# A change to a kernel

A Trainium2 kernel in raw Bass. Each change is traced through the code before it is run; then its result is given, and at the end why.

## The inputs

From the reference program:

~~~python
D_MODEL = 1024
BATCH = 1
SEQ = 512
DEPTH = 2
EPS = 1e-6
MLSTM_HEADS = 4
MLSTM_HEAD_DIM = 128
MLSTM_WIDTH = MLSTM_HEADS * MLSTM_HEAD_DIM
MLSTM_CHUNK = 128
CONV_GROUPS = 4
CONV_CH = D_MODEL // 2
CONV_K = 3
IN0_WIDTH = 4 * MLSTM_WIDTH + 2 * MLSTM_HEADS + 3 * CONV_CH
MIX0_WIDTH = MLSTM_WIDTH + CONV_CH
SB_HEADS = 16
SB_HEAD_DIM = D_MODEL // SB_HEADS
SB_BLOCK = 128
PEER_HEADS = 8
PEER_NKEYS = 128
PEER_EXPERTS = PEER_NKEYS * PEER_NKEYS
PEER_QDIM = 256
PEER_HALF = PEER_QDIM // 2
PEER_TOPK = 16
PEER_TOKEN_BLOCK = 128
kernel_name = "hybrid_mlstm_conv_stickbreak_peer"
_drawn_inputs = setup_inputs
def setup_inputs(seed: int = 0) -> dict:
    key = jax.random.key(seed)
    ks = iter(jax.random.split(key, 40))
    nrm = lambda shape, s: jax.random.normal(next(ks), shape, jnp.float32) * s
    gain = lambda n: 1.0 + 0.02 * jax.random.normal(next(ks), (n,), jnp.float32)
    D = D_MODEL
    inp = {}
    inp["x"] = nrm((BATCH, SEQ, D), 1.0)
    inp["c"] = nrm((BATCH, D), 1.0)
    inp["l0_ada_w"] = nrm((D, 6 * D), 0.2 * D ** -0.5)
    inp["l0_ada_b"] = nrm((6 * D,), 0.01)
    inp["l0_norm_mix"] = gain(D)
    inp["l0_w_in"] = nrm((D, IN0_WIDTH), D ** -0.5)
    inp["l0_b_igate"] = nrm((MLSTM_HEADS,), 0.5)
    inp["l0_b_fgate"] = jnp.linspace(3.0, 6.0, MLSTM_HEADS, dtype=jnp.float32) + nrm((MLSTM_HEADS,), 0.1)
    inp["l0_conv_w"] = nrm((CONV_K, CONV_CH), CONV_K ** -0.5)
    inp["l0_mlstm_norm"] = gain(MLSTM_WIDTH)
    inp["l0_w_out"] = nrm((MIX0_WIDTH, D), MIX0_WIDTH ** -0.5)
    inp["l0_norm_ffn"] = gain(D)
    inp["l0_peer_wq"] = nrm((D, PEER_HEADS * PEER_QDIM), D ** -0.5)
    inp["l0_peer_k1"] = nrm((PEER_NKEYS, PEER_HALF), PEER_HALF ** -0.5)
    inp["l0_peer_k2"] = nrm((PEER_NKEYS, PEER_HALF), PEER_HALF ** -0.5)
    inp["l0_peer_u"] = nrm((PEER_EXPERTS, D), D ** -0.5)
    inp["l0_peer_v"] = nrm((PEER_EXPERTS, D), PEER_HEADS ** -0.5)
    inp["l1_ada_w"] = nrm((D, 6 * D), 0.2 * D ** -0.5)
    inp["l1_ada_b"] = nrm((6 * D,), 0.01)
    inp["l1_norm_mix"] = gain(D)
    inp["l1_w_qkv"] = nrm((D, 3 * D), D ** -0.5)
    inp["l1_q_norm"] = gain(SB_HEAD_DIM)
    inp["l1_k_norm"] = gain(SB_HEAD_DIM)
    inp["l1_w_out"] = nrm((D, D), D ** -0.5)
    inp["l1_norm_ffn"] = gain(D)
    inp["l1_peer_wq"] = nrm((D, PEER_HEADS * PEER_QDIM), D ** -0.5)
    inp["l1_peer_k1"] = nrm((PEER_NKEYS, PEER_HALF), PEER_HALF ** -0.5)
    inp["l1_peer_k2"] = nrm((PEER_NKEYS, PEER_HALF), PEER_HALF ** -0.5)
    inp["l1_peer_u"] = nrm((PEER_EXPERTS, D), D ** -0.5)
    inp["l1_peer_v"] = nrm((PEER_EXPERTS, D), PEER_HEADS ** -0.5)
    return inp
def setup_inputs(seed=0):
    import zlib
    import numpy as np
    out = dict(_drawn_inputs(seed))
    spreads = {}
    factors = {'l0_b_igate': 43.312,
     'l0_mlstm_norm': 2.868,
     'l1_ada_b': 2.75,
     'l1_norm_mix': 3.281,
     'l1_q_norm': 6.577,
     'l1_k_norm': 6.454,
     'l1_norm_ffn': 10.156}
    for name, (base, spread) in spreads.items():
        noise = np.random.default_rng([zlib.crc32(name.encode()), seed]).standard_normal(out[name].shape)
        drawn = base * np.exp(spread * noise) if base else spread * noise
        out[name] = __import__('jax').numpy.asarray(drawn.astype(out[name].dtype))
    for name, factor in factors.items():
        out[name] = (out[name] * factor).astype(out[name].dtype)
    return out
~~~

## The kernel

This version passes the check below. Parts that the changes do not touch are left out, as marked.

~~~python
from contextlib import ExitStack
import concourse.bass as bass
from concourse import mybir
F32 = mybir.dt.float32
F32R = mybir.dt.float32r
BF16 = mybir.dt.bfloat16
U32 = mybir.dt.uint32
ALU = mybir.AluOpType
ACT = mybir.ActivationFunctionType
AX_X = mybir.AxisListType.X
ds = bass.ds
P = 128
SEQ = 512
D = 1024
DC = D // P
# ... lines 16 to 18 left out
SB_HEADS = 16
HD = D // SB_HEADS
# ... lines 21 to 25 left out
A_RING = 4
# ... lines 27 to 30 left out
DENSE_T = SEQ - FETCHED
DENSE_C = DENSE_T // P
# ... lines 33 to 63 left out
N_PAIRS = sum((end - first) * w for first, end, w in PAIRS)
PAIR_FROM = [sum((min(a, end) - min(a, first)) * w for first, end, w in PAIRS) for a in range(TOPK)]
# ... lines 66 to 74 left out
IN0 = 0
OUT0 = IN0 + N_IN
# ... lines 77 to 86 left out
RING = 4
LEAD = 3
ADA = 6 * DC
# ... lines 90 to 99 left out
NORMS = ("n0", "f0", "n1", "f1")
NORM_COUNTS = {"sq": DC, "acc": DC, "var": 1, "std": 1, "diag": 2, "rstd": 1, "y": DC, "hi": DC, "lo": DC}
BY_VECTOR = {"n0": 0, "f0": DC - 1, "n1": DC // 2, "f1": DC - 1}
SHIFT = {"n0": (0, 0), "f0": (0, 3 * DC), "n1": (1, 0), "f1": (1, 3 * DC)}
def counted(layer):
    return {name: n * layer for name, n in COUNTS.items()}
def normed(tag, name):
    return NORMS.index(tag) * NORM_COUNTS[name]
OUT_DOTS, V_DOTS, QKV_DOTS = 6, 18, 12
V_COL = OUT_DOTS
QKV_COL = V_COL + V_DOTS
# ... lines 111 to 117 stand in the diff
    return EVAC[:t + 1].count(kind)
def build(nc, stream, x_t, c, ada, ada_b, gains, gate_b, conv_w, mnorm, keys, qk_norm, u0, v0, u1, v1, out_t):
    ctx = ExitStack()
    base = -(-nc.sbuf_base // 64) * 64
    limit = nc.sbuf_usable_end
    place = [base]
    def sb(name, shape, dt=F32):
        size = mybir.dt.size(dt)
        for n in shape[1:]:
            size *= n
        t = nc.alloc_sbuf_tensor_at(name, shape, dt, offset=place[0])
        place[0] += -(-size // 64) * 64
        assert place[0] <= limit, (name, place[0], limit)
        return t
    ident = sb("ident", [P, P])
    identb = sb("identb", [P, P], BF16)
    ones = sb("ones", [P, P])
    mean = sb("mean", [P, 1])
    ones_r = sb("ones_r", [P, P], F32R)
# ... lines 137 to 139 left out
    halfones = sb("halfones", [P, P])
    negtri = sb("negtri", [P, P])
# ... lines 142 to 145 left out
    mod = sb("mod", [P, 2, ADA])
    adab = sb("adab", [P, 2, ADA])
    gain = sb("gain", [P, 4, DC])
    scol = sb("scol", [P, 4, DC])
    g1p = sb("g1p", [P, 4, DC])
    gateb = sb("gateb", [HEADS, 2])
    convw = sb("convw", [P, HEADS, 3])
    mnormc = sb("mnormc", [P, HEADS])
    qkn = sb("qkn", [P, 2])
# ... lines 155 to 160 stand in the diff
    raw = sb("raw", [P, RING, D])
    w_hi = sb("w_hi", [P, RING, D], F32R)
    w_lo = sb("w_lo", [P, RING, D], F32R)
    xT = sb("xT", [P, DC, SEQ])
    h_hi_at = place[0]
    h_hi = sb("h_hi", [P, DC, SEQ], F32R)
    h_lo_at = place[0]
    h_lo = sb("h_lo", [P, DC, SEQ], F32R)
    arena = place[0]
    KB = 1024
    ada_first = sb("ada_first", [P, DC, 2, D])
# ... lines 172 to 201 left out
    ada_more = sb("ada_more", [P, 2, D])
# ... lines 203 to 213 left out
    av = sb("av", [P, CH, D])
# ... lines 215 to 230 left out
    ada_out = sb("ada_out", [P, ADA_SPARE, D])
    place[0] = arena + 64 * KB
    ada_mid = sb("ada_mid", [P, ADA_SPARE, D])
# ... lines 234 to 264 left out
    h_rows = sb("h_rows", [P, D])
# ... lines 266 to 268 left out
    u_rows = sb("u_rows", [P, U_ROWS, D])
    assert place[0] <= limit - 4 * DENSE_T * 4 - (limit % 64)
    place[0] = arena
    y_rows = sb("y_rows", [P, DENSE_C, D])
# ... lines 273 to 285 left out
    v_rows = sb("v_rows", [P, V_ROWS, D])
    place[0] = h_hi_at
    fetched = sb("fetched", [P, D])
# ... lines 289 to 291 left out
    banks = ctx.enter_context(nc.psum_tensor("banks", [P, RING, SEQ], F32))
    bank = [banks[:, i, :] for i in range(RING)]
    gbank = [ctx.enter_context(nc.psum_tensor(f"gbank{i}", [P, QUAD, 2, NKEYS], F32)) for i in range(2)]
    misc = [gbank[i // 2][:, 2 * (i % 2):2 * (i % 2) + 2].rearrange("p t n e -> p (t n e)") for i in range(4)]
    keys_at = bank[2][:, 0:NKEYS]
    high_part = bank[2][:, NKEYS:]
    posf = gbank[1][:].rearrange("p (n t) m e -> p n (t m e)", n=2)
    sums = [[misc[2], misc[3]], [bank[2], bank[3]], [bank[0], bank[1]]]
    def square_sums_of(tag):
        return bank[3] if tag == "n1" else misc[0]
    sems = {}
    def S(name):
        if name not in sems:
            sems[name] = ctx.enter_context(nc.semaphore(name))
        return sems[name]
    landed = [S(f"landed{i}") for i in range(RING)]
    split_hi, split_lo, tile_done = S("split_hi"), S("split_lo"), S("tile_done")
# ... lines 309 to 313 left out
    def zq(h, j, n):
        b = (bank, misc)[h % 2][min(j, 2)]
        return b[:, 0:P] if j == 3 else b[:, n * P:]
    def obank(h):
        return (bank, misc)[h % 2][3]
    together = (1, 2, 4, 4)
    block = ctx.enter_context(nc.Block())
    @block.sync
    def _(sp_):
# ... lines 323 to 333 stand in the diff
                          ).then_inc(landed[t % RING], 16)
        def loads(first, end):
            rounds = (end - first) // RING
            with sp_.Fori(0, rounds) as i:
                for t in range(first, first + RING):
                    load_after(t, i * RING)
            for t in range(first + rounds * RING, end):
                load_after(t)
        def load_unit(layer, u):
            past = counted(layer)
            if u >= 2:
                sp_.wait_ge(S("acted"), past["acted"] + UNIT * (u - 1))
            own = ds((u * UNIT - KEPT) % NKEYS, UNIT)
            sp_.dma_start(gates[:, u % 2, :, :, :], g_dram[layer].rearrange("b p e t -> p b e t")[
                :, :, own, :]).then_inc(S(f"unit{u % 2}"), 16)
            if u * UNIT >= KEPT:
                if u == 2:
                    for s in range(4):
                        sp_.wait_ge(S(f"gel_stored{s}"), past["gel_stored"] + 16 * (NKEYS // 4 - 1))
                sp_.dma_start(gin[:, u % 2, :, :], gel_dram[layer].rearrange("e p t -> p e t")[
                    :, own, :]).then_inc(S(f"unit{u % 2}"), 16)
        done = RING
        for layer in range(2):
            past, v0_ = counted(layer), DENSE[layer] + NKEYS
            loads(done, DENSE[layer] + FIRST_UNIT_AT + UNIT_LEAD)
            for s in range(2):
                sp_.wait_ge(S(f"stored{s}"), past[f"stored{s}"] + 16 * PIECES * ((STORED + 1 - s) // 2))
            for s in range(4):
                sp_.wait_ge(S(f"gel_stored{s}"), past["gel_stored"] + 16 * (2 * UNIT // 4))
# ... lines 363 to 370 left out
        sp_.wait_ge(S("out_stored"), 16 * DC)
    @block.gpsimd
    def _(pool):
        def link(ins, n=[0]):
            n[0] += 1
            ins.then_inc(S("pool_link"), 1)
            pool.wait_ge(S("pool_link"), n[0])
        for dst, src in ((adab, ada_b), (gain, gains), (gateb, gate_b), (convw, conv_w), (mnormc, mnorm),
                         (keysT, keys), (qkn, qk_norm)):
            pool.dma_start(dst[:], src).then_inc(S("small_landed"), 16)
        for t, v in ((ident, 0.0), (identb, 0.0), (ones, 1.0), (mean, 1.0 / D), (halfones, 1.0), (negtri, -1.0),
                     (masked, MASKED), (causal, 1.0), (rowsel, 0.0)):
            last = pool.memset(t[:], v)
        link(last)
        for t in (ident, identb):
            pool.affine_select(out=t[:], in_=t[:], compare_op=ALU.not_equal, fill=1.0, base=0,
                               pattern=[[-1, P]], channel_multiplier=1)
        pool.affine_select(out=rowsel[:], in_=rowsel[:], compare_op=ALU.not_equal, fill=1.0, base=0,
                           pattern=[[-1, HEADS], [0, P]], channel_multiplier=1)
        for t in (negtri, masked):
# ... lines 391 to 394 left out
        pool.affine_select(out=halfones[:, 0:HD], in_=halfones[:, 0:HD], compare_op=ALU.is_ge, fill=0.0,
                           base=HD - 1, pattern=[[0, HD]], channel_multiplier=-1)
        pool.affine_select(out=halfones[:, HD:], in_=halfones[:, HD:], compare_op=ALU.is_ge, fill=0.0,
                           base=-HD, pattern=[[0, HD]], channel_multiplier=1)
        pool.iota(iota[:], [[1, P]], base=0, channel_multiplier=0,
                  allow_small_or_imprecise_dtypes=True).then_inc(S("const_ready"), 1)
        def low(t, off=0):
            s = t % RING
            pool.wait_ge(split_hi, t + 1 + off)
            pool.tensor_tensor(w_lo[:, s, :], raw[:, s, :], w_hi[:, s, :].bitcast(F32),
                               ALU.subtract).then_inc(split_lo, 1)
        def lows(first, end):
            wait(pool, split_lo, first)
            rounds = (end - first) // RING
            with pool.Fori(0, rounds) as i:
                for t in range(first, first + RING):
                    low(t, i * RING)
            for t in range(first + rounds * RING, end):
# ... lines 413 to 425 left out
        def peer(layer):
# ... lines 427 to 437 left out
            pool.wait_ge(tile_done, DENSE[layer] + NKEYS)
            for j in range(PICKS):
                v_fetch(layer, j)
                dotted = dot_beside(j - V_ROWS)
                if dotted is not None and dotted + U_ROWS - 1 < PICKS:
# ... lines 443 to 448 left out
    def _(act):
        def high(t, off=0):
            if t >= N_TILES:
                return
            s = t % RING
            act.wait_ge(landed[s], 16 * (t // RING + 1) + off * (16 // RING))
            wait(act, tile_done, t - RING + 1 + off)
            act.activation(w_hi[:, s, :], raw[:, s, :], ACT.Copy).then_inc(split_hi, 1)
        def link(ins, n=[0]):
            n[0] += 1
            ins.then_inc(S("act_link"), 1)
            act.wait_ge(S("act_link"), n[0])
        def square(tag, k, x_ready):
# ... lines 462 to 470 stand in the diff
            act.dma_start((ada_w, ada_more)[b // 2][:, b % 2, :], ada[2 * DC + n]).then_inc(S(f"ada{b}"), 16)
        def v_ada_load(i):
            act.wait_ge(S("ada_used"), 4 * DC + V_COL + max(i - 1, 0))
            act.dma_start(ada_w[:, i % 2, :], ada[6 * DC + V_COL + i]).then_inc(S(f"ada{i % 2}"), 16)
        def spare_load(tile, col, first, i):
            if i >= ADA_SPARE:
# ... lines 477 to 490 stand in the diff
            act.activation(root_mean[:], root_mean[:], ACT.Sqrt).then_inc(S("norm_std"), 1)
            for k in range(DC):
                act.wait_ge(S("norm_y"), normed(tag, "y") + k + 1)
                act.activation(h_hi[:, k, :], hw[:, k, :], ACT.Identity, bias=mod[:, l, part + k:part + k + 1]
                               ).then_inc(S("norm_hi"), 1)
        norm("n0")
# ... lines 497 to 514 left out
        def head_work(h, step):
            if step == 0:
                act.wait_ge(S("v_tp"), h + 1)
                act.activation(v_nat[:, :, 0:P], misc[3][:].rearrange("p (c n) -> p c n", c=CH),
                               ACT.Copy).then_inc(S("v_nat"), 1)
# ... lines 520 to 529 left out
        def conv_high(k):
            act.wait_ge(S("conv"), k + 1)
            act.activation(h_hi[:, HEADS + k, :], chT[:, k, :], ACT.Copy).then_inc(S("conv_hi"), 1)
        for m in range(N_IN):
            t = IN0 + m
            if m:
                high(t + LEAD)
            act.wait_ge(tile_done, t + 1)
            if m == N_IN - 1:
                conv_high(0)
            b = bank[t % RING]
            e = emptied_sem["a"]
            which, k = divmod(m - 1, 4)
            if m == 0:
                act.activation(li[:], b[0:HEADS, :].rearrange("p (c n) -> p c n", c=CH), ACT.Copy)
                act.activation(lf[:], b[32:32 + HEADS, :].rearrange("p (c n) -> p c n", c=CH), ACT.Copy
                               ).then_inc(e, 1)
            elif which == 0:
                act.activation(qT[:, k, :], b[:], ACT.Copy, scale=float(P) ** -0.5).then_inc(e, 1)
            elif which == 6:
                act.activation(oT[:, k, :], b[:], ACT.Sigmoid).then_inc(e, 1)
            else:
                act.activation((kT, vT, cbT, ccT, chT)[which - 1][:, k, :], b[:], ACT.Copy).then_inc(e, 1)
# ... lines 553 to 556 left out
            if m == ADA_FROM - 1:
                act.wait_ge(S("norm_lo"), normed("n0", "lo") + DC)
# ... lines 559 to 563 left out
        def mixed(h):
            act.wait_ge(S("mix"), h + 1)
            act.activation(h_hi[:, h, :], qT[:, h, :], ACT.Copy).then_inc(S("mix_hi"), 1)
        high(OUT0 + LEAD)
# ... lines 568 to 573 left out
        def projected_out(layer):
            for m in range(N_OUT):
                t = OUTP[layer] + m
                if m or layer:
                    high(t + LEAD)
                square(f"f{layer}", m, (emptied_sem["d"], emptied("d", t)))
# ... lines 580 to 586 left out
        def peer(layer):
            past = counted(layer)
            norm(f"f{layer}")
            def scores_out(m):
                act.wait_ge(S("scores"), past["scores"] + m + 1)
                act.activation(sc[:, m, :, :], misc[m % 2][:].rearrange("p (c n) -> p c n", c=CH),
                               ACT.Copy).then_inc(S("sc"), 1)
            for m in range(N_WQ):
                t = WQ[layer] + m
                high(t + LEAD)
                act.wait_ge(tile_done, t + 1)
                wait(act, S("scores"), past["scores"] + m - 1)
                act.activation(qs[:, m % 2, :], bank[t % RING][:], ACT.Copy
# ... lines 600 to 605 left out
            def u_tile(n, off=0, quads=()):
                t, s = t0 + n, n % 4
                high(t + LEAD, off)
                for q in quads:
                    gates_high(q)
                act.wait_ge(tile_done, t + 1 + off)
                wait(act, stored[s], past["gel_stored"] + 16 * (n // 4) + off * 4)
                act.activation(gel[:, s, :], bank[t % 2][:, 0:DENSE_T], ACT.Gelu).then_inc(emptied_sem["a"], 1)
# ... lines 614 to 626 left out
            first = 16
# ... lines 628 to 637 left out
            for n in range(2):
                act.activation(exT[:, n, :], misc[n][:, 0:DENSE_T], ACT.Copy).then_inc(S("exT"), 1)
            act.activation(gate_hi, misc[2][:, 0:DENSE_T], ACT.Copy).then_inc(S("exT"), 1)
            act.activation(keys_at, iota[:], ACT.Copy).then_inc(S("exT"), 1)
            act.wait_ge(S("exT"), past["exT"] + 3)
            act.activation(high_part, gate_hi.bitcast(F32), ACT.Copy).then_inc(S("exT"), 1)
# ... lines 644 to 651 left out
            def gates_high(q):
# ... lines 653 to 656 left out
                act.activation(stage[:, b % 2, :, o:o + QUAD], gbank[q % 2][:, :, 0].rearrange("p t e -> p e t"),
                               ACT.Copy).then_inc(S("g_hi"), 1)
# ... lines 659 to 663 left out
            def a_high(n, off=0):
                x = gel[:, n % 4, :] if n < KEPT else gin[:, n // UNIT % 2, n % UNIT, :]
                act.wait_ge(S("product"), past["product"] + n + 1 + off)
                act.activation(a_hi[:, n % A_RING, :], x, ACT.Copy).then_inc(S("a_hi"), 1)
# ... lines 668 to 695 left out
            def summed(c):
                if c < DENSE_C - 1:
                    act.wait_ge(S("acc"), past["acc"] + c + 1)
                else:
                    act.wait_ge(tile_done, t0 + 2 * NKEYS)
            for c in range(DENSE_C):
                summed(c)
                act.activation(y_rows[:, c, 0:SEQ], sums[c][0][:], ACT.Copy).then_inc(S("y_rows"), 1)
            if layer == 0:
                for k in range(DC):
                    square("n1", k, (emptied_sem["d"], emptied("d", t0 + 2 * NKEYS - DC + k)))
# ... lines 707 to 710 left out
        act.activation(negones_r[:], ones[:], ACT.Copy, scale=-1.0).then_inc(S("neg"), 1)
        act.activation(half_r[:], halfones[:], ACT.Copy).then_inc(S("half_r"), 1)
# ... lines 713 to 715 left out
        def v_out(k):
            act.wait_ge(S("av_tp"), k + 1)
            act.activation(av[:, :, k * P:(k + 1) * P], misc[k % 2][:].rearrange("p (c n) -> p c n", c=CH),
                           ACT.Copy).then_inc(S("av_out"), 1)
        for m in range(N_QKV):
            t = QKV1 + m
            high(t + LEAD)
            act.wait_ge(tile_done, t + 1)
            if m < 2 * DC:
# ... lines 725 to 727 left out
                act.activation(qf[:, m % 2, :], bank[t % RING][:], ACT.Copy
                               ).then_inc(emptied_sem["a"], 1)
            else:
# ... lines 731 to 733 left out
                act.activation(qf[:, m % 2, :], bank[t % RING][:], ACT.Copy
# ... lines 735 to 753 left out
        def stick_highs(h):
            wait(act, S("logw"), CH * h)
            for j in range(CH):
                act.wait_ge(S("sp"), CH * h + j + 1)
                act.activation(sp_hi[:, j, j * P:], sp[:, h % 2, j, j * P:], ACT.Copy
# ... lines 759 to 764 left out
        def mixed(h):
            o = HD * (h % 2)
            act.wait_ge(S("att_out"), h + 1)
            act.activation(h_hi[o:o + HD, h // 2, :], obank(h)[o:o + HD, :], ACT.Copy
# ... lines 769 to 782 left out
        for m in range(DC):
            act.wait_ge(emptied_sem["d"], emptied("d", N_TILES - 1) - DC + m + 1)
            act.dma_start(out_t[:, m, :], xT[:, m, :]).then_inc(S("out_stored"), 16)
    @block.tensor
    def _(pe):
        def tile(t, hi, lo, off=0, ready=None, width=SEQ, more=None):
            b = bank[t % RING]
            pe.wait_ge(split_lo, t + 1 + off)
# ... lines 791 to 793 left out
            for k in range(DC):
                if ready:
                    ready(k)
                wh = w_hi[:, t % RING, k * P:(k + 1) * P]
                wl = w_lo[:, t % RING, k * P:(k + 1) * P]
                out = b[:, 0:width]
                pe.matmul(out, wh, hi(k), start=(k == 0), stop=False)
                pe.matmul(out, wh, lo(k), start=False, stop=False)
                mm = pe.matmul(out, wl, hi(k), start=False, stop=(k == DC - 1))
            if more:
                mm = more(b)
            mm.then_inc(tile_done, 1)
        def h_tile(t, **kw):
            tile(t, lambda k: h_hi[:, k, :], lambda k: h_lo[:, k, :], **kw)
        def u_tile(t, off=0, ready=None):
            pe.wait_ge(split_lo, t + 1 + off)
            pe.wait_ge(emptied_sem["a"], emptied("a", t - 2) + off)
            out = bank[t % 2][:, 0:DENSE_T]
            for k in range(DC):
                if ready:
                    ready(k)
                wh = w_hi[:, t % RING, k * P:(k + 1) * P]
                wl = w_lo[:, t % RING, k * P:(k + 1) * P]
                pe.matmul(out, wh, h_hi[:, k, 0:DENSE_T], start=(k == 0), stop=False)
                pe.matmul(out, wh, h_lo[:, k, 0:DENSE_T], start=False, stop=False)
                mm = pe.matmul(out, wl, h_hi[:, k, 0:DENSE_T], start=False, stop=(k == DC - 1))
            mm.then_inc(tile_done, 1)
        def v_tile(layer, v):
            t = DENSE[layer] + NKEYS + v
            past = counted(layer)
            pe.wait_ge(split_lo, t + 1)
# ... lines 825 to 828 left out
            hi, lo = w_hi[:, t % RING, :], w_lo[:, t % RING, :]
            for c in range(DENSE_C):
                own = slice(c * P, (c + 1) * P)
                ah, al = a_hi[:, v % A_RING, own], a_lo[:, v % A_RING, own]
                for a, w in ((ah, hi), (al, hi), (ah, lo)):
                    for half in range(2):
                        mm = pe.matmul(sums[c][half][:], a, w[:, half * SEQ:(half + 1) * SEQ],
                                       start=(v == 0 and a is ah and w is hi), stop=(v == NKEYS - 1 and w is lo))
                if v == NKEYS - 1 and c < DENSE_C - 1:
                    mm.then_inc(S("acc"), 1)
            mm.then_inc(tile_done, 1)
        def turn_sums(layer):
# ... lines 841 to 843 left out
            for k in range(DC):
                if k >= 4:
                    pe.wait_ge(emptied_sem["d"], emptied("d", DENSE[layer] + 2 * NKEYS - DC + k - 4))
                own = slice(k * P, (k + 1) * P)
                for c in range(CH):
                    rows = y_rows[:, c, own] if c < DENSE_C else fetched[:, own]
                    last = pe.transpose(misc[k % 4][:, c * P:(c + 1) * P], rows, ident[:])
                last.then_inc(S("turned"), 1)
        def norm(tag):
            first, out = BY_VECTOR[tag], square_sums_of(tag)
            if first:
                pe.wait_ge(S("norm_acc"), normed(tag, "acc") + first)
                for c in range(CH):
                    pe.matmul(out[:, c:c + 1], acc[:, c * P:(c + 1) * P], mean[:], start=(c == 0), stop=False,
                              skip_group_check=True)
            for k in range(first, DC):
                pe.wait_ge(S("norm_sq"), normed(tag, "sq") + k + 1)
                for c in range(CH):
                    last = pe.matmul(out[:, c:c + 1], sq[:, k % 2, c * P:(c + 1) * P], mean[:],
                                     start=(k == 0 and c == 0), stop=(k == DC - 1), skip_group_check=True)
                last.then_inc(S("norm_acc"), 1)
            for n in range(2):
                pe.wait_ge(S("norm_diag"), normed(tag, "diag") + n + 1)
                last = pe.matmul(misc[1][:], ones_r[:], diag[:, n].rearrange("p c t -> p (c t)"), start=(n == 0),
                                 stop=(n == 1))
            last.then_inc(S("norm_rstd"), 1)
        def begin(t):
            pe.wait_ge(split_lo, t + 1)
            if t >= RING:
                pe.wait_ge(emptied_sem[EVAC[t - RING]], emptied(EVAC[t - RING], t - RING))
        def highs(t, k, first):
            w = slice(k * P, (k + 1) * P)
            pe.matmul(bank[t % RING][:], w_hi[:, t % RING, w], h_hi[:, k, :], start=first, stop=False)
            pe.matmul(bank[t % RING][:], w_lo[:, t % RING, w], h_hi[:, k, :], start=False, stop=False)
        def lows(t, k, last):
            mm = pe.matmul(bank[t % RING][:], w_hi[:, t % RING, k * P:(k + 1) * P], h_lo[:, k, :], start=False,
                           stop=last)
            if last:
                mm.then_inc(tile_done, 1)
        def first_tiles(tag, t0):
            for t in (t0, t0 + 1):
                begin(t)
                for k in range(DC):
                    if t == t0:
                        pe.wait_ge(S("norm_hi"), normed(tag, "hi") + k + 1)
                    highs(t, k, k == 0)
            for t in (t0, t0 + 1):
                for k in range(DC):
                    if t == t0:
                        pe.wait_ge(S("norm_lo"), normed(tag, "lo") + k + 1)
                    lows(t, k, k == DC - 1)
        def ring_by_rows(t0, ks, by_rows, hi_ready, lo_ready):
            for n, k in enumerate(ks[:by_rows]):
                hi_ready(k)
                for t in range(t0, t0 + RING):
                    if n == 0:
                        begin(t)
                    highs(t, k, n == 0)
                lo_ready(k)
                for t in range(t0, t0 + RING):
                    lows(t, k, False)
            for t in range(t0, t0 + RING):
                for k in ks[by_rows:]:
                    if t == t0:
                        hi_ready(k)
                    highs(t, k, False)
                    if t == t0:
                        lo_ready(k)
                    lows(t, k, k == ks[-1])
        pe.wait_ge(S("const_ready"), 1)
        pe.wait_ge(S("ones_r"), 1)
        norm("n0")
        def head_work(h, step):
            if step == 0:
                wait(pe, S("hm_var"), h)
                for k in range(CH - 1):
                    last = pe.transpose(misc[2][:, k * P:(k + 1) * P], kT[:, h, k * P:(k + 1) * P], ident[:])
                last.then_inc(S("k_tp"), 1)
                for k in range(CH):
                    last = pe.transpose(misc[3][:, k * P:(k + 1) * P], vT[:, h, k * P:(k + 1) * P], ident[:])
                last.then_inc(S("v_tp"), 1)
                pe.matmul(misc[0][:], rowsel[:, h, :], mrow[:], start=True, stop=True).then_inc(S("m_mm"), 1)
                for k in range(CH):
                    c_ = slice(k * P, (k + 1) * P)
# ... lines 928 to 940 left out
            elif step == 2:
# ... lines 942 to 944 left out
                for b, vn, st, done in ((misc[1], lambda k: ones[:], P, "den"),
                                        (misc[2], lambda k: v_nat[:, k, 0:P], 0, "num")):
                    for k in range(CH):
                        c_ = slice(k * P, (k + 1) * P)
                        last = pe.matmul(b[:, c_], vn(k), pt[:, c_], start=True, stop=(k == 0))
                        if k:
                            last = pe.matmul(b[:, c_], state[:, k - 1, st:st + P], qw[:, h, c_],
                                             start=False, stop=True)
                    last.then_inc(S(done), 1)
                pe.matmul(misc[0][:], rowsel[:, h, :], emrow[:], start=True, stop=True
                          ).then_inc(S("em_mm"), 1)
# ... lines 956 to 965 stand in the diff
                pe.wait_ge(S("row_r"), 1)
                for k in range(CH):
                    last = pe.transpose(misc[0][:, k * HEADS:(k + 1) * HEADS], rrow[:, k, :],
                                        ident[0:HEADS, 0:HEADS])
                last.then_inc(S("r_tp"), 1)
            if m == 10:
# ... lines 972 to 977 left out
                for k in range(CH):
                    last = pe.transpose(misc[1][:, k * HEADS:(k + 1) * HEADS], wrow[:, k, :],
                                        ident[0:HEADS, 0:HEADS])
                last.then_inc(S("w_tp"), 1)
            if m == HEADS_FROM:
                pe.wait_ge(S("cols"), 3)
                pe.wait_ge(emptied_sem["a"], emptied("a", IN0 + 12))
# ... lines 985 to 996 left out
        ring_by_rows(OUT0, [*range(HEADS, DC), *range(HEADS)], HEADS, mixed_high, mixed_low)
        for m in range(RING, N_OUT):
            h_tile(OUT0 + m)
        def peer(layer):
# ... lines 1001 to 1018 left out
            def turn_h():
                for k in range(DC):
                    out = gbank[1][:].rearrange("p t n e -> p (t n) e")[:, k, :]
                    for n, h in enumerate((h_hi, h_lo)):
                        last = pe.matmul(out, h[:, k, DENSE_T:].bitcast(F32), ident[:], start=(n == 0),
# ... lines 1024 to 1033 left out
            for n in range(3):
                pe.wait_ge(S("ex"), past["ex"] + n + 1)
                for k in range(CH):
                    last = pe.transpose(misc[n][:, k * P:(k + 1) * P],
                                        ex[:, n, k, :, :].rearrange("p h k -> p (h k)"), ident[:])
# ... lines 1039 to 1068 left out
        def turn_v(k):
            pe.wait_ge(emptied_sem["a"], emptied("a", QKV1 + 2 * DC + k))
            wait(pe, S("av_out"), k - 1)
            for j in range(CH):
                last = pe.transpose(misc[k % 2][:, j * P:(j + 1) * P], qf[:, k % 2, j * P:(j + 1) * P],
                                    ident[:])
# ... lines 1075 to 1088 left out
        def logits(h):
            o, m = HD * (h % 2), h // 2
            for j in range(CH):
                if 2 <= h and j < 3:
                    pe.wait_ge(S("att"), CH * (h - 2) + together[j])
                pe.matmul(zq(h, j, j), ak[o:o + HD, m, j * P:(j + 1) * P], aq[o:o + HD, m, j * P:],
                          start=(j < 3), stop=False, skip_group_check=True)
                last = pe.matmul(zq(h, j, j)[:, 0:P], identb[:], masked[:], start=False, stop=True,
# ... lines 1097 to 1111 left out
        def weighted(h):
            o = HD * (h % 2)
# ... lines 1114 to 1116 left out
            for j in range(CH):
                pe.wait_ge(S("att"), CH * h + j + 1)
                last = pe.matmul(obank(h)[o:o + HD, j * P:], av[:, j, h * HD:(h + 1) * HD],
# ... lines 1120 to 1134 left out
    def _(dve):
        links = [0]
        def link(ins):
            links[0] += 1
            ins.then_inc(S("dve_link"), 1)
            dve.wait_ge(S("dve_link"), links[0])
        def ada_dot(row, dst):
            dve.tensor_tensor_reduce(row, row, cvec[:], 1.0, 0.0, ALU.mult, ALU.add, dst).then_inc(S("ada_used"), 1)
        def v_mod_dot(i):
            dve.wait_ge(S(f"ada{i % 2}"), 16 * (DC + i // 2 + 1))
            ada_dot(ada_w[:, i % 2, :], mod[:, 1, V_COL + i:V_COL + i + 1])
        def spare_dot(tile, col, r):
            b = r % ADA_SPARE
            dve.wait_ge(S(f"ada_spare{b}"), 16 * (r // ADA_SPARE + 1))
            dve.tensor_tensor_reduce(tile[:, b, :], tile[:, b, :], cvec[:], 1.0, 0.0, ALU.mult, ALU.add,
                                     mod[:, 1, col:col + 1]).then_inc(S("ada_used"), 1)
        def biased(first, end):
            return dve.tensor_tensor(mod[:, 1, first:end], mod[:, 1, first:end], adab[:, 1, first:end], ALU.add)
        def columns(n, l, part):
            return dve.scalar_tensor_tensor(out=scol[:, n, :], in0=mod[:, l, part + DC:part + 2 * DC], scalar=1.0,
                                     in1=gain[:, n, :], op0=ALU.add, op1=ALU.mult)
        def add_square(tag, k):
            dve.wait_ge(S("norm_sq"), normed(tag, "sq") + k + 1)
            if k == 0:
                dve.tensor_copy(acc[:], sq[:, 0, :]).then_inc(S("norm_acc"), 1)
            else:
                dve.wait_ge(S("norm_acc"), normed(tag, "acc") + k)
                dve.tensor_tensor(acc[:], acc[:], sq[:, k % 2, :], ALU.add).then_inc(S("norm_acc"), 1)
        def root(tag):
            dve.wait_ge(S("norm_acc"), normed(tag, "acc") + DC)
            dve.tensor_scalar(root_mean[:], square_sums_of(tag)[:, 0:CH], EPS, None, ALU.add).then_inc(S("norm_var"), 1)
            dve.wait_ge(S("norm_std"), normed(tag, "std") + 1)
# ... lines 1167 to 1170 left out
            for n, part_ in enumerate((root_hi[:].bitcast(F32), root_lo[:])):
                dve.tensor_tensor(diag[:, n], ident[:].unsqueeze(1).to_broadcast(wide),
                                  part_.unsqueeze(2).to_broadcast(wide), ALU.mult).then_inc(S("norm_diag"), 1)
            dve.wait_ge(S("norm_rstd"), normed(tag, "rstd") + 1)
        def norm(tag, n):
            l, part = SHIFT[tag]
            for k in range(DC):
                dve.scalar_tensor_tensor(out=hw[:, k, :], in0=xT[:, k, :], scalar=scol[:, n, k:k + 1], in1=misc[1][:],
                                         op0=ALU.mult, op1=ALU.mult).then_inc(S("norm_y"), 1)
            for k in range(DC):
                dve.wait_ge(S("norm_y"), normed(tag, "y") + k + 1)
                dve.wait_ge(S("norm_hi"), normed(tag, "hi") + k + 1)
                dve.scalar_tensor_tensor(out=h_lo[:, k, :], in0=hw[:, k, :], scalar=mod[:, l, part + k:part + k + 1],
                                         in1=h_hi[:, k, :].bitcast(F32), op0=ALU.add, op1=ALU.subtract
                                         ).then_inc(S("norm_lo"), 1)
        def x_update(t, m, n, off=0, width=SEQ):
            dve.wait_ge(tile_done, t + 1 + off)
            if emptied("d", t) > DC:
                dve.wait_ge(emptied_sem["d"], emptied("d", t) - DC + off)
            x = xT[:, m, 0:width]
            dve.scalar_tensor_tensor(out=x, in0=bank[t % RING][:, 0:width], scalar=g1p[:, n, m:m + 1],
                                     in1=x, op0=ALU.mult, op1=ALU.add
                                     ).then_inc(emptied_sem["d"], 1)
        def first_dots(k):
            dve.wait_ge(S(f"ada_first{k}"), 16)
            for n in range(2):
# ... lines 1197 to 1212 stand in the diff
            dve.scalar_tensor_tensor(out=h_lo[:, k, :], in0=hw[:, k, :], scalar=mod[:, 0, k:k + 1],
# ... lines 1214 to 1224 stand in the diff
        dve.tensor_scalar(t1[:].bitcast(U32), lf[:].bitcast(U32), NO_SIGN, None, ALU.bitwise_and
                          ).then_inc(S("row_abs"), 1)
        H = P // 2
        dve.memset(v_nat[:, :, P:], 1.0)
        dve.memset(scanb[:, :, :, 0:H], 0.0)
        dve.memset(scanm[:, :, :, 0:H], LOWEST)
        link(dve.memset(small[:], 0.0))
        dve.wait_ge(S("row_ln"), 1)
        link(dve.scalar_tensor_tensor(out=scanb[:, 0, :, H:], in0=lf[:], scalar=0.0, in1=t1[:],
                                      op0=ALU.min, op1=ALU.subtract))
# ... lines 1235 to 1238 left out
        scan(scanb, ALU.add)
# ... lines 1240 to 1245 left out
        for k in range(CH):
            link(dve.tensor_tensor(small[:, 1, k:k + 1], small[:, 0, k:k + 1], cm[:, k, P - 1:P], ALU.max))
            link(dve.tensor_tensor(small[:, 0, k + 1:k + 2], small[:, 1, k:k + 1], bsum[:, k, P - 1:P], ALU.add))
# ... lines 1249 to 1251 left out
        dve.tensor_scalar(small[:, 2, 0:CH], small[:, 1, 0:CH], -1.0, None, ALU.mult)
        dve.tensor_tensor(emrow[:], mrow[:], bsum, ALU.add).then_inc(S("row_m"), 1)
        def first_ada(n):
            b = n % 4
            dve.wait_ge(S(f"ada{b}"), 16 * (n // 4 + 1))
            ada_dot((ada_w, ada_more)[b // 2][:, b % 2, :], mod[:, 0, 2 * DC + n:2 * DC + n + 1])
# ... lines 1258 to 1273 left out
        def head_work(h, step):
            w0, w1, w2, hm = pt[:], qw[:, h, :], den_w[:, h, :], qT[:, h, :]
            if step == 0:
                dve.wait_ge(S("k_tp"), h + 1)
                for k in range(CH - 1):
                    last = dve.tensor_scalar(k_nat[:, k, :], misc[2][:, k * P:(k + 1) * P],
                                             gcols[:, 1, k, h:h + 1], None, ALU.mult)
# ... lines 1281 to 1287 left out
                link(dve.tensor_tensor(w0, w0, misc[1][:], ALU.mult))
                dve.tensor_tensor(by_chunk(w0), by_chunk(w0), causal[:].unsqueeze(1).to_broadcast([P, CH, P]),
                                  ALU.mult).then_inc(S("pt"), 1)
            elif step == 1:
                dve.wait_ge(S("iw_mm"), h + 1)
                dve.tensor_tensor(w1, qT[:, h, :], misc[2][:], ALU.mult).then_inc(S("qw"), 1)
                dve.wait_ge(S("state_mm"), h + 1)
                link(dve.tensor_copy(state[:, 0, :], misc[3][:, 0:2 * P]))
                for k in range(1, CH - 1):
                    src = misc[3][:, 2 * P:] if k == 1 else misc[0][:, 0:2 * P]
                    last = dve.scalar_tensor_tensor(out=state[:, k, :], in0=state[:, k - 1, :],
                                                    scalar=decay_b[:, h, k:k + 1], in1=src, op0=ALU.mult,
                                                    op1=ALU.add)
# ... lines 1301 to 1303 left out
            elif step == 2:
# ... lines 1305 to 1309 left out
                dve.tensor_tensor(hm, misc[2][:], w2, ALU.mult).then_inc(S("hm"), 1)
            else:
                dve.wait_ge(S("hm"), h + 1)
                dve.wait_ge(S("hm_ss"), h + 1)
                dve.tensor_scalar(w2, misc[3][:], 1.0 / P, EPS, ALU.mult, ALU.add).then_inc(S("hm_var"), 1)
                if h == HEADS - 1:
                    for k in range(HEADS):
                        dve.wait_ge(S("conv_hi"), k + 1)
                        dve.tensor_tensor(h_lo[:, HEADS + k, :], chT[:, k, :], h_hi[:, HEADS + k, :].bitcast(F32),
# ... lines 1319 to 1323 left out
                link(dve.tensor_tensor(hm, hm, w2, ALU.mult))
        def mix(h):
            dve.wait_ge(emptied_sem["a"], N_IN - HEADS + h + 1)
            dve.scalar_tensor_tensor(out=qT[:, h, :], in0=qT[:, h, :], scalar=mnormc[:, h:h + 1],
                                     in1=oT[:, h, :], op0=ALU.mult, op1=ALU.mult).then_inc(S("mix"), 1)
        def mix_low(h):
            dve.wait_ge(S("mix"), h + 1)
            dve.wait_ge(S("mix_hi"), h + 1)
            dve.tensor_tensor(h_lo[:, h, :], qT[:, h, :], h_hi[:, h, :].bitcast(F32), ALU.subtract
                              ).then_inc(S("mix_lo"), 1)
        def convolve(k):
            dve.wait_ge(emptied_sem["a"], 22 + k)
            u, y = ccT[:, k, :], chT[:, k, :]
            link(dve.tensor_tensor(u, ccT[:, k, :], chT[:, k, :], ALU.mult))
            link(dve.tensor_scalar(y, u, convw[:, k, 2:3], None, ALU.mult))
            for n in (1, 2):
                link(dve.scalar_tensor_tensor(out=chT[:, k, n:], in0=ccT[:, k, 0:SEQ - n],
                                              scalar=convw[:, k, 2 - n:3 - n], in1=chT[:, k, n:],
                                              op0=ALU.mult, op1=ALU.add))
            dve.tensor_tensor(y, y, cbT[:, k, :], ALU.mult).then_inc(S("conv"), 1)
# ... lines 1344 to 1378 left out
        def peer(layer):
# ... lines 1380 to 1452 left out
            dve.scalar_tensor_tensor(out=expert[:], in0=last_ex[0], scalar=float(NKEYS), in1=last_ex[1],
                                     op0=ALU.mult, op1=ALU.add).then_inc(S("picked"), 1)
# ... lines 1455 to 1461 left out
            def low(t, off=0):
                s = t % RING
                dve.wait_ge(split_hi, t + 1 + off)
                dve.tensor_tensor(w_lo[:, s, :], raw[:, s, :], w_hi[:, s, :].bitcast(F32),
                                  ALU.subtract).then_inc(split_lo, 1)
# ... lines 1467 to 1492 left out
            def add_row(j):
# ... lines 1494 to 1499 left out
                if j == 0:
                    add = dve.tensor_scalar(fetched[:], row, share[:, 0:1], None, ALU.mult)
                else:
                    dve.wait_ge(S("added"), past["added"] + j)
                    add = dve.scalar_tensor_tensor(out=fetched[:], in0=row, scalar=share[:, j:j + 1], in1=fetched[:],
                                                   op0=ALU.mult, op1=ALU.add)
                add.then_inc(S("added"), 1)
            def product(n, off=0):
# ... lines 1508 to 1518 left out
                dve.tensor_tensor(x[:, REST:], x[:, REST:], stage[:, STORED % 2, (n - KEPT) % NKEYS, :],
                                  ALU.mult).then_inc(S("product"), 1)
            def a_low(n, off=0):
                hi, lo = a_hi[:, n % A_RING, :], a_lo[:, n % A_RING, :]
# ... lines 1523 to 1527 left out
            for n in range(U_EARLY, NKEYS):
                if n == U_GATED:
                    dve.wait_ge(split_lo, DENSE[layer] + U_GATED + LOW_AHEAD)
# ... lines 1531 to 1554 left out
            def summed(c):
                if c < DENSE_C - 1:
                    dve.wait_ge(S("acc"), past["acc"] + c + 1)
                else:
                    dve.wait_ge(tile_done, DENSE[layer] + 2 * NKEYS)
# ... lines 1560 to 1562 left out
            for k in range(DC):
# ... lines 1564 to 1566 left out
                dve.scalar_tensor_tensor(out=xT[:, k, :], in0=misc[k % 4][:],
                                         scalar=g1p[:, 2 * layer + 1, k:k + 1], in1=xT[:, k, :], op0=ALU.mult,
                                         op1=ALU.add).then_inc(emptied_sem["d"], 1)
# ... lines 1570 to 1618 left out
        def mixed_low(h):
            o = HD * (h % 2)
            dve.wait_ge(S("o_hi"), h + 1)
            dve.tensor_tensor(h_lo[o:o + HD, h // 2, :], obank(h)[o:o + HD, :],
                              h_hi[o:o + HD, h // 2, :].bitcast(F32), ALU.subtract).then_inc(S("o_lo"), 1)
# ... lines 1624 to 1680 left out
~~~

## The check

Each version is built for the chip and then run in the instruction-level simulator with its race detector on. The run must end, and the outputs must be finite and agree with the reference within bounds. A version can fail by a data race, a semaphore race, a deadlock, NaN or inf, wrong values, a read of memory that it has not written, or a refusal by the build. The simulator fills memory that was never written with NaN and refuses most reads of bytes that still belong to an earlier tile.

## Change 1, to the kernel above

~~~diff
--- before.py
+++ after.py
@@ -111,7 +111,7 @@
 OUT1_COL = QKV_COL + QKV_DOTS
 N_ADA = 10 * DC
 ADA_SPARE = 4
-DOTS_AHEAD = 4
+DOTS_AHEAD = 3
 EVAC = evacuators()
 assert len(EVAC) == N_TILES
 def emptied(kind, t):
@@ -155,6 +155,7 @@
     keysT = sb("keysT", [P, 2, 2, NKEYS])
     cvec = sb("cvec", [P, D])
     adacol = sb("adacol", [P, 2])
+    gain_b = sb("gain_b", [P, DC])
     grant = sb("grant", [P, 1])
     hot_at = place[0]
     ada_w = sb("ada_w", [P, 2, D])
@@ -323,11 +324,26 @@
         def load(i, s):
             sp_.dma_start(raw[:, s, :], stream[ds(i * RING + s, 1), :, :].rearrange("a p n -> p (a n)")
                           ).then_inc(landed[s], 16)
-        for k in range(RING):
-            load(0, k)
-        for k in range(DC):
+        def load_x(q):
+            rows = slice(2 * q, 2 * q + 2)
+            sp_.dma_start(xT[:, rows, :], x_t[:, rows, :]).then_inc(S(f"x_landed{q}"), 16)
+        def load_first_ada(k):
             sp_.dma_start(ada_first[:, k, :, :], ada[0:2 * DC].rearrange("(s k) p n -> k p s n", s=2)[k]
                           ).then_inc(S(f"ada_first{k}"), 16)
+        sp_.dma_start(cvec[:], c.partition_broadcast(P)).then_inc(S("c_landed"), 16)
+        load_first_ada(0)
+        load_x(0)
+        load_x(1)
+        load_first_ada(1)
+        load_x(2)
+        load_x(3)
+        load(0, 0)
+        load(0, 1)
+        load_first_ada(2)
+        load(0, 2)
+        load(0, 3)
+        for k in range(3, DC):
+            load_first_ada(k)
         def load_after(t, off=0):
             sp_.wait_ge(split_lo, t - RING + 1 + off)
             sp_.dma_start(raw[:, t % RING, :], stream[ds(t + off, 1), :, :].rearrange("a p n -> p (a n)")
@@ -462,9 +478,6 @@
             act.wait_ge(*x_ready)
             wait(act, S("norm_acc"), normed(tag, "acc") + k - 1)
             act.activation(sq[:, k % 2, :], xT[:, k, :], ACT.Square).then_inc(S("norm_sq"), 1)
-        small_in = [(xT[:], x_t), (cvec[:], c.partition_broadcast(P))]
-        act.dma_start(small_in[0][0], small_in[0][1]).then_inc(S("x_landed"), 16)
-        act.dma_start(small_in[1][0], small_in[1][1]).then_inc(S("c_landed"), 16)
         def ada_load(n):
             b = n % 4
             wait(act, S("ada_used"), n - 3)
@@ -477,14 +490,17 @@
                 act.wait_ge(S("ada_used"), 4 * DC + col + i - ADA_SPARE + 1)
             b = (first + i) % ADA_SPARE
             act.dma_start(tile[:, b, :], ada[6 * DC + col + i]).then_inc(S(f"ada_spare{b}"), 16)
-        act.wait_ge(S("const_ready"), 1)
-        act.activation(ones_r[:], ones[:], ACT.Copy).then_inc(S("ones_r"), 1)
-        for t in range(RING):
-            high(t)
         act.wait_ge(S("c_landed"), 16)
         act.activation(cvec[:], cvec[:], ACT.Silu).then_inc(S("silu"), 1)
         for k in range(DC):
-            square("n0", k, (S("x_landed"), 16))
+            square("n0", k, (S(f"x_landed{k // 2}"), 16))
+            if k == 2:
+                act.wait_ge(S("const_ready"), 1)
+                act.activation(ones_r[:], ones[:], ACT.Copy).then_inc(S("ones_r"), 1)
+            if k in (5, 6):
+                high(k - 5)
+        for t in range(2, RING):
+            high(t)
         def norm(tag):
             l, part = SHIFT[tag]
             act.wait_ge(S("norm_var"), normed(tag, "var") + 1)
@@ -956,10 +972,39 @@
             else:
                 pe.wait_ge(S("hm_sq"), h + 1)
                 pe.matmul(misc[3][:], ones[:], qw[:, h, :], start=True, stop=True).then_inc(S("hm_ss"), 1)
+        def in_tiles():
+            first = range(IN0, IN0 + RING)
+            early = range(DOTS_AHEAD)
+            def part(t, k, w, h, stop=False):
+                return pe.matmul(bank[t][:], w[:, t, k * P:(k + 1) * P], h[:, k, :], start=(k == 0 and w is w_hi
+                                 and h is h_hi), stop=stop)
+            for k in early:
+                pe.wait_ge(S("norm_hi"), normed("n0", "hi") + k + 1)
+                for t in first:
+                    if k == 0:
+                        pe.wait_ge(split_hi, t + 1)
+                    part(t, k, w_hi, h_hi)
+            for k in early:
+                pe.wait_ge(S("norm_lo"), normed("n0", "lo") + k + 1)
+                for t in first:
+                    part(t, k, w_hi, h_lo)
+            for t in first:
+                pe.wait_ge(split_lo, t + 1)
+                for k in early:
+                    part(t, k, w_lo, h_hi)
+            for k in range(DOTS_AHEAD, DC):
+                pe.wait_ge(S("norm_hi"), normed("n0", "hi") + k + 1)
+                for t in first:
+                    part(t, k, w_hi, h_hi)
+                    part(t, k, w_lo, h_hi)
+                pe.wait_ge(S("norm_lo"), normed("n0", "lo") + k + 1)
+                for t in first:
+                    mm = part(t, k, w_hi, h_lo, stop=(k == DC - 1))
+                    if k == DC - 1:
+                        mm.then_inc(tile_done, 1)
         for m in range(N_IN):
             if m == 0:
-                ring_by_rows(IN0, [*range(DC)], DC - 2, lambda k: pe.wait_ge(S("norm_hi"), normed("n0", "hi") + k + 1),
-                             lambda k: pe.wait_ge(S("norm_lo"), normed("n0", "lo") + k + 1))
+                in_tiles()
             elif m >= RING:
                 h_tile(IN0 + m)
             if m == 7:
@@ -1197,16 +1242,20 @@
                 last = dve.tensor_tensor_reduce(ada_first[:, k, n, :], ada_first[:, k, n, :], cvec[:], 1.0, 0.0,
                                                 ALU.mult, ALU.add, mod[:, 0, n * DC + k:n * DC + k + 1])
             link(last)
-            dve.tensor_tensor(mod[:, 0, k:k + 1], mod[:, 0, k:k + 1], adab[:, 0, k:k + 1], ALU.add)
-            link(dve.tensor_tensor(mod[:, 0, DC + k:DC + k + 1], mod[:, 0, DC + k:DC + k + 1],
-                                   adab[:, 0, DC + k:DC + k + 1], ALU.add))
-            link(dve.scalar_tensor_tensor(out=scol[:, 0, k:k + 1], in0=mod[:, 0, DC + k:DC + k + 1], scalar=1.0,
-                                          in1=gain[:, 0, k:k + 1], op0=ALU.add, op1=ALU.mult))
+        def first_columns(k):
+            dve.scalar_tensor_tensor(out=scol[:, 0, k:k + 1], in0=mod[:, 0, DC + k:DC + k + 1],
+                                     scalar=gain[:, 0, k:k + 1], in1=gain_b[:, k:k + 1], op0=ALU.mult, op1=ALU.add)
+            link(dve.tensor_tensor(mod[:, 0, k:k + 1], mod[:, 0, k:k + 1], adab[:, 0, k:k + 1], ALU.add))
         dve.wait_ge(S("silu"), 1)
+        first_dots(0)
         dve.wait_ge(S("small_landed"), 16 * 7)
-        link(dve.tensor_scalar(qkn[:, 0:1], qkn[:, 0:1], float(HD) ** -0.5, None, ALU.mult))
-        for k in range(DOTS_AHEAD):
+        dve.tensor_scalar(qkn[:, 0:1], qkn[:, 0:1], float(HD) ** -0.5, None, ALU.mult)
+        link(dve.scalar_tensor_tensor(out=gain_b[:], in0=adab[:, 0, DC:2 * DC], scalar=1.0, in1=gain[:, 0, :],
+                                      op0=ALU.add, op1=ALU.mult))
+        first_columns(0)
+        for k in range(1, DOTS_AHEAD):
             first_dots(k)
+            first_columns(k)
         root("n0")
         def first_low(k):
             dve.wait_ge(S("norm_hi"), normed("n0", "hi") + k + 1)
@@ -1214,11 +1263,14 @@
                                      in1=h_hi[:, k, :].bitcast(F32), op0=ALU.add, op1=ALU.subtract
                                      ).then_inc(S("norm_lo"), 1)
         for k in range(DC):
+            if k >= DOTS_AHEAD:
+                first_dots(k)
+                first_columns(k)
             dve.scalar_tensor_tensor(out=hw[:, k, :], in0=xT[:, k, :], scalar=scol[:, 0, k:k + 1], in1=misc[1][:],
                                      op0=ALU.mult, op1=ALU.mult).then_inc(S("norm_y"), 1)
-            if k + DOTS_AHEAD < DC:
-                first_dots(k + DOTS_AHEAD)
-            first_low(k)
+            if k:
+                first_low(k - 1)
+        first_low(DC - 1)
         dve.wait_ge(emptied_sem["a"], 1)
         dve.tensor_scalar(li[:], li[:], gateb[:, 0:1], None, ALU.add)
         link(dve.tensor_scalar(lf[:], lf[:], gateb[:, 1:2], None, ALU.add))
~~~

### Trace

1. The diff, hunk by hunk.
 - `DOTS_AHEAD` goes from 4 to 3.
 - `gain_b` [P, DC] fp32 is added to SBUF.
 - The sync queue now loads `cvec`, `xT` in four pieces (`x_landed0` to `x_landed3`), `ada_first` and the first four `raw` slots in a new order.
 - The Scalar queue loses its `x_landed` and `c_landed` DMAs.
 - On ScalarE, the `ones_r` copy and `high(0..3)` move from before the squares into and behind the square loop.
 - On TensorE, `in_tiles` replaces `ring_by_rows` for tiles 0 to 3 in banks 0 to 3, with `split_hi`, `split_lo`, `norm_hi`, `norm_lo` and `tile_done`.
 - On VectorE, `first_dots` is split, `first_columns` uses `gain_b`, and `first_low` runs one step behind.

2. `gain_b`: 8 fp32 is 32 bytes a partition, rounded to 64, so later offsets move by 64 bytes. Growth is small and the total cannot be formed from the printed lines. Does anything read it before it is written? Its writer is the `scalar_tensor_tensor` over `adab` and `gain`, after `small_landed` reaches 16 * 7 and closed by `link`, and `first_columns(0)` comes after. That gives (adab + 1) * gain, and `scol = mod * gain + gain_b` equals (mod + adab + 1) * gain, the old formula, with `mod` taken before its bias on the scale half. The scale half never receives its bias separately in these lines, and the printed uses need only `scol`. Values agree.

3. Sync loads: `cvec[:]` is written once and posts `c_landed`, and ScalarE waits 16 before the in-place Silu. `load_x(q)` writes rows 2q and 2q+1, and square k waits `x_landed{k // 2}` at 16: k = 0 and 1 use q = 0, k = 4 uses q = 2, k = 7 uses q = 3. Each semaphore has one DMA, so 16 means all the data landed, as the Trainium skill says under DMA: Bandwidth & Descriptors. VectorE reads `xT` in `hw` with no `x_landed` wait of its own. It passes `root("n0")` first, which waits `norm_acc` at 8, and that needs all eight squares. Ordered.

4. ScalarE's start order is now: wait `c_landed`, Silu, then for k in 0..7 `square("n0", k, ...)`, with the body `if k == 2:` after the call for that k. The block that was removed had `act.wait_ge(S("const_ready"), 1)` and the `ones_r` copy before any square. Which waits inside a square could depend on what now comes later?

 The square's lines are:
 `act.wait_ge(*x_ready)`
 `wait(act, S("norm_acc"), normed(tag, "acc") + k - 1)`
 `act.activation(sq[:, k % 2, :], ...).then_inc(S("norm_sq"), 1)`

 For n0, `normed` is 0. k = 0 asks for -1 and k = 1 asks for 0, so neither holds anything. k = 2 asks for `norm_acc` >= 1, as slot 0 of `sq` must have been consumed. The definition of `wait` is left out, but its other uses, such as `tile_done` at `t - RING + 1`, fit a plain wait at that value, and the two-slot `sq` needs it here.

5. Who raises `norm_acc` for n0? `BY_VECTOR["n0"]` is 0, so `add_square` on VectorE has no n0 turn. In TensorE's `norm("n0")`, `first` is 0 and the loop runs k = 0..7: wait `norm_sq` at k + 1, four matmuls with `mean`, then `last.then_inc(S("norm_acc"), 1)`. So the first increment comes from TensorE after square 0.

 What stands before that on TensorE? The printed, unchanged lines are:
 `pe.wait_ge(S("const_ready"), 1)`
 `pe.wait_ge(S("ones_r"), 1)`
 `norm("n0")`

 `norm("n0")` uses `ones_r` only at its end, in the `diag` matmuls, but the wait is placed ahead of the whole call. No hunk touches those three lines; the TensorE hunk begins after `head_work`.

6. Following the two streams with numbers. GpSimd raises `const_ready` to 1 by itself. ScalarE issues square 0 (`norm_sq` 1) and square 1 (`norm_sq` 2). At k = 1 neither added `if` fires. At k = 2, `square` waits `norm_acc` >= 1 while `norm_acc` is 0. TensorE passes `const_ready` and waits `ones_r` >= 1 while `ones_r` is 0. The only printed increment of `ones_r` is on the copy placed after square 2 in ScalarE's program order. TensorE cannot reach the matmul that raises `norm_acc`; ScalarE cannot pass its wait to reach the copy. Could the copy start first regardless? The Trainium skill's TensorE page calls the ScalarE queue strict FIFO, and the blocking wait belongs to the earlier instruction on that stream. The cycle closes.

7. What the other engines do meanwhile. VectorE has `silu`, so it runs `first_dots` and `first_columns` for k = 0..2, then halts in `root("n0")` on `norm_acc` at 8. GpSimd's lows need `split_hi` for tiles 0 onwards, which come from `high(0)` after square 5, never reached. Sync finishes its initial list, then `load_after` waits `split_lo`. None of these raises `ones_r` or `norm_acc`, so nothing outside breaks the cycle.

8. The rest, briefly. `in_tiles`: for t = 0..3, the k = 0 `w_hi`/`h_hi` matmul has `start` true and every other has it false, each tile in its own bank. `split_lo` is waited at t + 1 before `w_lo` is read, and `split_hi` before `w_hi`. `stop` and `tile_done` come at k = 7 once per tile, four increments in tile order. The omitted terms are none: early k gets hi*hi, hi*lo and lo*hi, later k likewise. No fault appears there.

 `first_low` one step behind: pass k issues `hw[k]` before waiting `norm_hi` for k - 1, and ScalarE's `high` part in `norm` needs `norm_y` k + 1. No cycle: `norm_y` is raised first. `first_dots(k)` for k >= 3 waits `ada_first{k}`, loaded by sync with no wait ahead of it.

 `first_columns(k)`: the `scol` write precedes the linked `mod` add, so the `link` posted by the later VectorE instruction stands behind it. Whether the race detector counts that is not needed here, since the run cannot get as far as the `hw` product.

9. Weighing. The cycle of step 6 does not depend on timing: DMAs may land in any order, and ScalarE still meets `norm_acc` >= 1 before the `ones_r` copy while TensorE demands `ones_r` before its first square sum. It arises in the prologue, before any output is stored. No build refusal shows in the printed lines, and the data orders examined hold up to that point. The forecast is that the run stops with ScalarE and TensorE waiting on each other.

Verdict before the run: it deadlocks (chance of passing: 3 in 100).

### Result

The version deadlocked.

~~~text
DeadlockException: Deadlock detected!
simulate(): machine quiescent with 20 timeline(s) still parked — deadlock:
  core 0 I-10061: parked on SemWait { wait: SyncWait { sync_type: semaphore, id: 153, ant_name: Some("ones_r"), wait_mode: sem_ge_imm, wait_value: Some(1), wait_reg: None }, receive_overhead_ns: 12 }
  core 0 I-1060: parked on SemWait { wait: SyncWait { sync_type: semaphore, id: 104, ant_name: Some("split_hi"), wait_mode: sem_ge_reg, wait_value: None, wait_reg: Some("Pool_tmp_1057") }, receive_overhead_ns: 35 }
  core 0 I-26545: parked on SemWait { wait: SyncWait { sync_type: semaphore, id: 151, ant_name: Some("norm_acc"), wait_mode: sem_ge_imm, wait_value: Some(8), wait_reg: None }, receive_overhead_ns: 7 }
[cut]
~~~

## Trying a fix

Step 6 found it. I-10061 is TensorE's wait for `ones_r` at 1; I-26545 is `root` on VectorE at `norm_acc` 8; I-1060 is GpSimd at `split_hi`. ScalarE's `norm_acc` wait at 1 likely sits in the cut part. The copy must precede square 2; behind square 1 suffices.

~~~diff
--- before.py
+++ after.py
@@ -495,5 +495,5 @@
         for k in range(DC):
             square("n0", k, (S(f"x_landed{k // 2}"), 16))
-            if k == 2:
+            if k == 1:
                 act.wait_ge(S("const_ready"), 1)
                 act.activation(ones_r[:], ones[:], ACT.Copy).then_inc(S("ones_r"), 1)
~~~

Squares 0 and 1 need no `norm_acc`, and `const_ready` comes from GpSimd alone, so `ones_r` rises before square 2 waits; TensorE then counts `norm_acc` up to 8. The patch adds no space or semaphore, and the build already reached simulation. The risk is a fault hidden later: the `in_tiles` order, the unbiased scale half of `mod`, or a left-out wait on the old `x_landed`. The printed orders look closed, so a pass is likely. Chance of passing: 88 in 100.

The patched version passed the check.

The run confirms that with the copy behind square 1 the program ends with right values; the patched version was not run on a chip. The patch cures the cycle and gives up only square 2's place ahead of the copy. "The copy must precede square 2" is too strong: TensorE's `ones_r` wait could instead move inside `norm`, ahead of the `diag` matmuls that read `ones_r`.

## Why change 1 failed

The rule comes from the code's own wait order, with the strict FIFO ScalarE queue from the Trainium skill's TensorE page: an increment must not stand behind a wait that can be met only by work which itself stands behind a wait for that increment. Before the change, the `ones_r` copy preceded every square and waited only for GpSimd's `const_ready`, which protected these lines. A chip would hang too (not run): no engine raises either semaphore.

The trace in hindsight. The forecast was right, and step 6 decided it. Steps 4 and 5 supply its values and hold: waits of -1, 0 and 1 for k = 0, 1, 2, and an n0 `first` of 0. Step 7 holds as well: VectorE halts in `root` and Pool lacks `split_hi`.

Step 4 took the meaning of `wait` from its other uses, its definition being left out; the deadlock fits that reading. Step 8's remark on `first_columns` named no fault, and the pass of the patched version, which leaves those lines alone, shows that the checker accepts them.

To carry over. When a copy that raises a semaphore is moved behind other work on its engine, check whether a wait in that work depends, directly or through other engines, on an increment that stands behind a wait for this semaphore in its own engine's program.
